# A change to a kernel

A Trainium2 kernel in Tile. Each change is traced through the code before it is run; then its result is given, and at the end why.

## The inputs

From the reference program:

~~~python
D_MODEL = 1024
BATCH = 1
SEQ = 1024
DEPTH = 1
N_META = 16
D_MIX = D_MODEL
D_ATTN = D_MIX // 2
D_CONV = D_MIX - D_ATTN
ATTN_HEADS = 4
HEAD_DIM = D_ATTN // (2 * ATTN_HEADS)
V_HEAD_DIM = 2 * HEAD_DIM
ROPE_DIM = HEAD_DIM // 4
ROPE_THETA = 500000.0
CONV_WIDTH = 31
D_FF = 4 * D_MODEL
Q_BLOCK = 128
EPS = 1e-6
N_Q_COLS = ATTN_HEADS * 2 * HEAD_DIM
N_K_COLS = ATTN_HEADS * 2 * HEAD_DIM
N_V_COLS = ATTN_HEADS * V_HEAD_DIM
N_C_COLS = 2 * D_CONV
D_IN = N_Q_COLS + N_K_COLS + N_V_COLS + N_C_COLS
kernel_name = "hymba_diffattn_conformer_hybrid"
_drawn_inputs = setup_inputs
def setup_inputs(seed: int = 0) -> dict:
    key = jax.random.key(seed)
    ks = jax.random.split(key, 20)
    f = jnp.float32
    n = lambda k, shape, s: (jax.random.normal(k, shape, f) * s).astype(f)
    return {
        "x": n(ks[0], (BATCH, SEQ, D_MODEL), 1.0),
        "meta_tokens": n(ks[1], (N_META, D_MODEL), 1.0),
        "norm1_gain": 1.0 + n(ks[2], (DEPTH, D_MODEL), 0.02),
        "w_in": n(ks[3], (DEPTH, D_MODEL, D_IN), D_MODEL ** -0.5),
        "q_norm_gain": 1.0 + n(ks[4], (DEPTH, HEAD_DIM), 0.02),
        "k_norm_gain": 1.0 + n(ks[5], (DEPTH, HEAD_DIM), 0.02),
        "lambda_q1": n(ks[6], (DEPTH, HEAD_DIM), 0.1),
        "lambda_k1": n(ks[7], (DEPTH, HEAD_DIM), 0.1),
        "lambda_q2": n(ks[8], (DEPTH, HEAD_DIM), 0.1),
        "lambda_k2": n(ks[9], (DEPTH, HEAD_DIM), 0.1),
        "subln_gain": 1.0 + n(ks[10], (DEPTH, V_HEAD_DIM), 0.02),
        "conv_w": n(ks[11], (DEPTH, CONV_WIDTH, D_CONV), CONV_WIDTH ** -0.5),
        "conv_b": n(ks[12], (DEPTH, D_CONV), 0.02),
        "conv_ln_gain": 1.0 + n(ks[13], (DEPTH, D_CONV), 0.02),
        "conv_ln_bias": n(ks[14], (DEPTH, D_CONV), 0.02),
        "w_out": n(ks[15], (DEPTH, D_MIX, D_MODEL), D_MIX ** -0.5),
        "norm2_gain": 1.0 + n(ks[16], (DEPTH, D_MODEL), 0.02),
        "w_up": n(ks[17], (DEPTH, D_MODEL, D_FF), D_MODEL ** -0.5),
        "w_down": n(ks[18], (DEPTH, D_FF, D_MODEL), D_FF ** -0.5),
    }
def setup_inputs(seed=0):
    import zlib
    import numpy as np
    out = dict(_drawn_inputs(seed))
    spreads = {}
    factors = {'norm1_gain': 2.851,
     'q_norm_gain': 6.126,
     'k_norm_gain': 5.251,
     'lambda_q1': 4.294,
     'lambda_k2': 8.0,
     'subln_gain': 5.054,
     'conv_b': 4.123,
     'conv_ln_gain': 6.486,
     'conv_ln_bias': 7.658,
     'norm2_gain': 3.51}
    for name, (base, spread) in spreads.items():
        noise = np.random.default_rng([zlib.crc32(name.encode()), seed]).standard_normal(out[name].shape)
        drawn = base * np.exp(spread * noise) if base else spread * noise
        out[name] = __import__('jax').numpy.asarray(drawn.astype(out[name].dtype))
    for name, factor in factors.items():
        out[name] = (out[name] * factor).astype(out[name].dtype)
    return out
~~~

## The kernel

This version passes the check below. Parts that the changes do not touch are left out, as marked.

~~~python
import math
from contextlib import ExitStack
import concourse.bass as bass
import concourse.tile as tile
from concourse import mybir
from concourse.masks import make_identity
from concourse._compat import with_exitstack
F32 = mybir.dt.float32
F32R = mybir.dt.float32r
BF16 = mybir.dt.bfloat16
AF = mybir.ActivationFunctionType
ALU = mybir.AluOpType
AX = mybir.AxisListType
P = 128
D = 1024
NT = 8
NMETA = 16
NPOS = NMETA + NT * P
NH = 4
HD = 64
TAPS = 31
NF = 4096
EPS = 1e-6
NSLOT = 8
MASKED = -1e30
LATER = -200000
LOOK = 2
UQB = 2
FIN = 3
VPOS = (3,4)
APOSN = (3, 6)
SPOS = (4,6)
VBANK = "ssxxxxxxs"
C0 = -1
W0 = 12
AOUT = (16, 18, 20, 22, 24, 26, 28, 30)
KLAG = 1
YD = (0,2)
LNA = (0,1,2,3,4,5,6,7)
LNS = (0,2)
BLAG = 1
PRI = -150
XPA = (2,)
QG = 3
QDI = 1
WR = 2
W1T = 5
UT = 12
WRB = 2
WSB = 3
WPB = 7
NE = 3
RVB = 4
@with_exitstack
def hybrid_layer_kernel(
    ctx: ExitStack,
    tc: tile.TileContext,
# ... lines 58 to 71 left out
):
    nc = tc.nc
    V, S, T, G = nc.vector, nc.scalar, nc.tensor, nc.gpsimd
    cp = ctx.enter_context(tc.tile_pool(name="cp", bufs=1))
    sp = ctx.enter_context(tc.tile_pool(name="sp", bufs=3))
    big_pool = tc.tile_pool(name="big", bufs=NSLOT, reuse_waits="tile")
    big = big_pool.__enter__()
    dr = ctx.enter_context(tc.tile_pool(name="dr", bufs=1, space=bass.MemoryType.DRAM))
    tr_pool = tc.tile_pool(name="trp", bufs=2, space=bass.MemoryType.PSUM, reuse_waits="tile")
    trp = tr_pool.__enter__()
    ps_a = tc.tile_pool(name="ps_a", bufs=6, space=bass.MemoryType.PSUM, reuse_waits="tile")
    pa = ps_a.__enter__()
    def slot(shape, dt, name):
        return big.tile(shape, dt, tag="slot", name=name)
    def tmp(shape, dt, name):
        return sp.tile(shape, dt, tag="tmp", name=name, bufs=4)
    def small(shape, name, bufs=2):
        return sp.tile(shape, F32, tag=name, name=name, bufs=bufs)
    def tr_bank(name):
        return trp.tile([P, 4, P], F32, tag="tr", name=name)
    RS = G
    warm = cp.tile([P, 1], F32, tag="warm", name="warm")
    G.memset(warm, 0.0)
    S.activation(warm, warm, AF.Exp)
    ident = cp.tile([P, P], F32, tag="ident", name="ident")
    make_identity(nc, ident)
    identb = cp.tile([P, P], BF16, tag="identb", name="identb")
    V.tensor_copy(identb, ident)
    maskb = cp.tile([P, P], BF16, tag="maskb", name="maskb")
# ... lines 101 to 103 left out
    mhalf = cp.tile([P, 8], F32, tag="mhalf", name="mhalf")
    G.memset(mhalf, -0.5)
    def rsqrt_of(dst, ss, eps):
        parts, n = ss.shape
        ms = small([P, 8], "ms", 4)[:parts, :n]
        RS.tensor_scalar(ms, ss, eps, None, ALU.add)
        G.tensor_tensor(out=dst, in0=ms, in1=mhalf[:parts, :n], op=ALU.pow)
    def split(hi, lo, src, eng=None):
        S.activation(hi, src, AF.Copy)
        (eng or V).tensor_tensor(out=lo, in0=src, in1=hi.bitcast(F32), op=ALU.subtract)
    def load_row(w, src, k, gain=None, eng=None):
        raw = sp.tile([P, 512], F32, tag="raw", name="raw", bufs=4)
        nc.sync.dma_start(raw, src[k * P:(k + 1) * P, :])
        if gain is None:
            split(w[:, 0, k, :], w[:, 1, k, :], raw, eng)
        else:
            g = gain[:, k:k + 1]
            S.activation(w[:, 0, k, :], raw, AF.Identity, scale=g)
            V.scalar_tensor_tensor(w[:, 1, k, :], raw, g, w[:, 0, k, :].bitcast(F32), ALU.mult, ALU.subtract)
    def load_half(src, name, gain=None, pool=None):
        w = (pool or wpool[0]).tile([P, 2, 4, 512], F32R, tag="slot", name=name)
        for k in range(4):
            load_row(w, src, k, gain)
        return w
    def load_in(g, pools=(None, None)):
        return [load_half(w_in[512 * hf:512 * hf + 512, 512 * g:512 * g + 512], f"w{g}{hf}",
                          gains[:, 0, 4 * hf:4 * hf + 4], pools[hf]) for hf in range(2)]
    wpool = [None]
    wp_a = tc.tile_pool(name="wp_a", bufs=2, reuse_waits="tile")
    wpool[0] = wp_a.__enter__()
    yt_pool = tc.tile_pool(name="yt_pool", bufs=1, side="right", reuse_waits="tile")
    ytp = yt_pool.__enter__()
    cv_pool = tc.tile_pool(name="cv_pool", bufs=1, side="right", reuse_waits="tile")
    cvp = cv_pool.__enter__()
    xm = cp.tile([P, 8, 48], F32R, tag="xm", name="xm")
    G.memset(xm.bitcast(F32), 0.0)
    mraw = slot([NMETA, D], F32, "mraw")
    nc.sync.dma_start(mraw, meta)
    xs = [slot([P, 4, D], F32, f"xs{g}") for g in range(2)]
    for t in range(2):
        nc.sync.dma_start(xs[0][:, t, :], x[t * P:(t + 1) * P, :])
    gains = cp.tile([P, 2, 8], F32, tag="gains", name="gains")
    nc.sync.dma_start(gains, ngains)
    xT = []
    for c in range(4):
        xT.append(slot([P, 2, 8, 260], F32R, f"xT{c}"))
    def xcol(t):
        return 4 + P * (t % 2)
    def norm_tile(src, parts, dst, t=-1):
        ss = small([P, 1], "ss")
        junk = sp.tile([P, D], BF16, tag="tmp", name="junk", bufs=4)
        S.activation(junk[:parts, :], src, AF.Square, accum_out=ss[:parts])
        rs = small([P, 1], "rs")
        rsqrt_of(rs[:parts], ss[:parts], D * EPS)
        V.tensor_scalar(src, src, rs[:parts, 0:1], D ** 0.5, ALU.mult, ALU.mult)
        for hf in range(2):
            bank = pa.tile([P, 4, P], F32, tag="mm", name="xtr") if t in XPA else tr_bank("xtr")
            for q in range(4):
                k = hf * 4 + q
                T.transpose(bank[:, q, :parts], src[:, k * P:(k + 1) * P], ident[:parts, :parts])
            dst(hf, bank)
    def meta_dst(hf, bank):
        ks = slice(4 * hf, 4 * hf + 4)
        split(xm[:, ks, 0:NMETA], xm[:, ks, 32:32 + NMETA], bank[:, :, :NMETA])
    norm_tile(mraw, NMETA, meta_dst)
# ... lines 169 to 173 left out
    def x_tile(t):
        def tok_dst(hf, bank):
            c0 = xcol(t)
            split(xT[t // 2][:, 0, 4 * hf:4 * hf + 4, c0:c0 + P],
                  xT[t // 2][:, 1, 4 * hf:4 * hf + 4, c0:c0 + P], bank)
        norm_tile(xs[t // 4][:, t % 4, :], P, tok_dst, t)
# ... lines 180 to 182 left out
    for t in range(2, 8):
        nc.sync.dma_start(xs[t // 4][:, t % 4, :], x[t * P:(t + 1) * P, :])
    for t in range(2, 8):
        x_tile(t)
    cvec = cp.tile([P, 4, 4], F32, tag="cvec", name="cvec")
    nc.sync.dma_start(cvec, cols)
    cw = cvp.tile([P, 4, TAPS], F32, tag="cw", name="cw")
    nc.sync.dma_start(cw, taps)
    V.tensor_scalar(cw, cw, 0.5, None, ALU.mult)
    lnh = cp.tile([P, 2, 4], F32, tag="lnh", name="lnh")
    V.tensor_scalar(lnh[:, 0, :], cvec[:, :, 1], 0.5, None, ALU.mult)
    V.tensor_scalar(lnh[:, 1, :], cvec[:, :, 2], 0.5, None, ALU.mult)
    gsub = cp.tile([P, 1], F32, tag="gsub", name="gsub")
    V.tensor_scalar(gsub, cvec[:, 0, 3:4], (1.0 - 0.2) * P ** 0.5, None, ALU.mult)
    gq = tmp([P, HD], F32, "gq")
    gk = tmp([P, HD], F32, "gk")
    nc.sync.dma_start(gq, q_gain.partition_broadcast(P))
    nc.sync.dma_start(gk, k_gain.partition_broadcast(P))
    rtab = tmp([P, 9, 2, 8], F32, "rtab")
    nc.sync.dma_start(rtab, rope)
    tab_pool = tc.tile_pool(name="tab_pool", bufs=1, side="right", reuse_waits="tile")
    tbp = tab_pool.__enter__()
    qtab = tbp.tile([P, 9, 2, 16], F32, tag="qtab", name="qtab")
    ktab = tbp.tile([P, 9, 2, 16], F32, tag="ktab", name="ktab")
# ... lines 207 to 213 left out
    gqk = cp.tile([P, HD], F32, tag="gqk", name="gqk")
    V.memset(gqk, 1.0)
    V.tensor_tensor(out=gqk[:, 16:], in0=gq[:, 16:], in1=gk[:, 16:], op=ALU.mult)
    V.tensor_scalar(gqk[:, 16:], gqk[:, 16:], HD ** 0.5, None, ALU.mult)
    lraw = tmp([P, 4, HD], F32, "lraw")
    nc.sync.dma_start(lraw, lams.partition_broadcast(P))
    lpr = tmp([P, 2, HD], F32, "lpr")
    V.tensor_tensor(out=lpr, in0=lraw[:, 0:2, :], in1=lraw[:, 2:4, :], op=ALU.mult)
    lsum = cp.tile([P, 2], F32, tag="lsum", name="lsum")
    V.tensor_reduce(lsum, lpr, axis=AX.X, op=ALU.add)
    lexp = cp.tile([P, 2], F32, tag="lexp", name="lexp")
    S.activation(lexp, lsum, AF.Exp)
    nlam = cp.tile([P, 1], F32, tag="nlam", name="nlam")
    V.tensor_tensor(out=nlam, in0=lexp[:, 1:2], in1=lexp[:, 0:1], op=ALU.subtract)
    V.tensor_scalar(nlam, nlam, -(0.8 - 0.6 * math.exp(-0.3 * 0)), None, ALU.add)
    NK = NPOS // 2
    KO = NMETA // 2
    csum = cvp.tile([P, 4, 15], F32, tag="csum", name="csum")
    V.tensor_tensor(out=csum, in0=cw[:, :, 30:1:-2], in1=cw[:, :, 29::-2], op=ALU.add)
    cb2 = cvp.tile([P, 4], F32, tag="cb2", name="cb2")
    V.tensor_scalar(cb2, cvec[:, :, 0], 2.0, None, ALU.mult)
    yt = ytp.tile([P, 4, NPOS], F32, tag="yt", name="yt")
    def fir(dst, src, k0, tap, n, bias, ka, kb):
        if bias is None:
            S.activation(dst[:, ka - k0:kb - k0], src[:, ka:kb], AF.Copy, scale=tap(0))
        else:
            S.activation(dst[:, ka - k0:kb - k0], src[:, ka:kb], AF.Identity, bias=bias, scale=tap(0))
        for d in range(1, n):
            lo = max(ka, d)
            o = dst[:, lo - k0:kb - k0]
            V.scalar_tensor_tensor(o, src[:, lo - d:kb - d], tap(d), o, ALU.mult, ALU.add)
    cab = {}
    def conv_taps(j, ka, kb, which):
        hb = yt[:, j, :].rearrange("p (s k) -> p s k", s=2)
        def even(d):
            return cw[:, j, TAPS - 1 - 2 * d:TAPS - 2 * d]
        def odd(d):
            return cw[:, j, TAPS - 2 - 2 * d:TAPS - 1 - 2 * d]
        def both(d):
            return csum[:, j, d:d + 1] if d < 15 else even(d)
        with tc.high_priority(offset=LATER):
            if ka == 0:
                cab[j] = [cvp.tile([P, NK - KO + o], F32, tag=n, name=n) for n, o in (("ca", 0), ("cb", 1), ("cc", 0))]
# ... lines 257 to 261 left out
            if "c" in which:
                xs_ = cvp.tile([P, NK], F32, tag="cx", name="cx")
# ... lines 264 to 268 left out
                V.tensor_tensor(out=y[:, :, 1], in0=cc, in1=cb[:, 1:], op=ALU.subtract)
    def three(ps, st, mv, first, last, more=False):
        T.matmul(ps, st[0], mv[0], start=first, stop=False, skip_group_check=more)
        T.matmul(ps, st[0], mv[1], start=False, stop=False, skip_group_check=more)
        T.matmul(ps, st[1], mv[0], start=False, stop=last, skip_group_check=more)
    for jp in range(2):
        if jp == 0:
            wu.append(load_in(4, (big, big)))
            wk_ = load_in(1, (big, None))
        w = wu[jp]
        order = [(0, 0), (0, 1)] if jp == 0 else []
        order += [(c, jj) for jj in range(2) for c in range(4) if (c, jj) not in order]
        for c, jj in order:
            pu = []
            for ag in range(2):
                ps = pa.tile([P, 512], F32, tag="mm", name="pu")[:, :260]
                f0 = 256 * jj + P * ag
                for k in range(8):
                    wk = w[k // 4]
                    three(ps, (wk[:, 0, k % 4, f0:f0 + P], wk[:, 1, k % 4, f0:f0 + P]),
                          (xT[c][:, 0, k, :], xT[c][:, 1, k, :]), k == 0, k == 7)
                pu.append(ps)
            th = tmp([P, 260], F32, "th")
            S.activation(th, pu[1], AF.Tanh, scale=0.5)
            for n0, n1, k0 in ((4, 260, KO + P * c), (0, 4, 2 * c)):
# ... lines 294 to 299 left out
    def proj(w, t, bank=None):
        if bank is None:
            bank = pa.tile([P, 512], F32, tag="mm", name="pq")
        if t is None:
            for k in range(8):
                wk = w[k // 4]
                for part in range(2):
                    T.matmul(bank[:48, :], xm[:, k, :], wk[:, part, k % 4, :],
                             start=k == 0 and part == 0, stop=k == 7 and part == 1)
            both = tmp([P, 512], F32, "pm")[:NMETA, :]
            S.activation(both, bank[32:32 + NMETA, :], AF.Copy)
            V.tensor_tensor(out=both, in0=both, in1=bank[:NMETA, :], op=ALU.add)
            return both
        for k in range(8):
            c0 = xcol(t)
            st = (xT[t // 2][:, 0, k, c0:c0 + P], xT[t // 2][:, 1, k, c0:c0 + P])
            wk = w[k // 4]
            three(bank, st, (wk[:, 0, k % 4, :], wk[:, 1, k % 4, :]), k == 0, k == 7)
        return bank
    def sumsq(ps, n):
        ss = small([P, 8], "ss8")
        for g in range(8):
            junk = sp.tile([P, HD], BF16, tag="junk", name="junk3", bufs=2)
            S.activation(junk[:n], ps[:, g * HD:(g + 1) * HD], AF.Square, accum_out=ss[:n, g:g + 1])
        return ss
    def rope_inplace(v, tab, tt, n):
        m1 = tmp([P, 2, 8, 2, 8], F32, "rot")
        V.tensor_tensor(out=m1[:n].rearrange("p a g h d -> p a g (h d)"),
                        in0=v[:, :, 0:16].unsqueeze(1).broadcast_to([n, 2, 8, 16]),
                        in1=tab[:n, tt].unsqueeze(2).broadcast_to([n, 2, 8, 16]), op=ALU.mult)
        V.tensor_tensor(out=v[:, :, 0:16].rearrange("p g (h d) -> p g h d", h=2),
                        in0=m1[:n, 0], in1=m1[:n, 1, :, ::-1, :], op=ALU.add)
    kst = [slot([P, 4, NPOS], F32R, f"kst{hp}") for hp in range(2)]
    kpend = []
    kn_pool = tc.tile_pool(name="kn_pool", bufs=2, side="right", reuse_waits="tile")
    knp = kn_pool.__enter__()
    def k_front(tt):
        n = NMETA if tt == 0 else P
        ps = proj(wk_, None if tt == 0 else tt - 1)
        ss = sumsq(ps, n)
        rk = small([P, 8], "rk")
        rsqrt_of(rk[:n], ss[:n], HD * EPS)
        kn = knp.tile([P, 512], F32, tag="kn", name="kn", bufs=KLAG + 1)[:n]
        kv = kn.rearrange("p (g d) -> p g d", d=HD)
        V.tensor_tensor(out=kv, in0=ps.rearrange("p (g d) -> p g d", d=HD),
                        in1=rk[:n].unsqueeze(2).broadcast_to([n, 8, HD]), op=ALU.mult)
        rope_inplace(kv, ktab, tt, n)
        return tt, kn
    def k_back(tt, kn):
        n = NMETA if tt == 0 else P
        c0 = 0 if tt == 0 else NMETA + P * (tt - 1)
        for hp in range(2):
            kt = knp.tile([P, 2, 4, HD], F32R, tag="kt", name="kt", bufs=2)[:n]
            src = kn.rearrange("p (a h c d) -> p a h c d", a=2, h=2, c=2)[:, hp]
            split(kt[:, :, 0::3, :], kt[:, :, 1:3, :], src)
            bank = tr_bank("ktr")
            ktf = kt.bitcast(F32).rearrange("p h b d -> p (h b d)")
            for q in range(4):
                T.transpose(bank[:, q, :n], ktf[:, q * P:(q + 1) * P], ident[:n, :n])
            S.activation(kst[hp][:, :, c0:c0 + n], bank[:, :, :n], AF.Copy)
    for tt in range(9 + KLAG):
        if tt < 9:
            kpend.append(k_front(tt))
        if tt >= KLAG:
            k_back(*kpend.pop(0))
    kn_pool.__exit__(None, None, None)
    wq_ = load_in(0, (None, big))
    qs = slot([P, NT, 512], F32, "qs")
    r8 = cp.tile([P, NT, 8], F32, tag="r8", name="r8")
    for t in range(NT):
# ... lines 370 to 373 left out
        V.tensor_tensor(out=qv, in0=ps.rearrange("p (g d) -> p g d", d=HD),
                        in1=gqk.unsqueeze(1).broadcast_to([P, 8, HD]), op=ALU.mult)
# ... lines 376 to 381 left out
    ps_b = tc.tile_pool(name="ps_b", bufs=2, space=bass.MemoryType.PSUM, reuse_waits="tile")
    pb = ps_b.__enter__()
    st_pool = tc.tile_pool(name="st_pool", bufs=1, side="right", reuse_waits="tile")
    stp = st_pool.__enter__()
    def xbank(name):
        return pb.tile([P, 4, P], F32, tag="x", name=name, bufs=2).rearrange("p a b -> p (a b)")
    def vbank(t):
        if VBANK[t] == "x":
            return xbank("pv")
        return pb.tile([P, 1024], F32, tag="s", name="pv")[:, :512]
    state = {}
    def conv_norm(t):
        cs = slice(t * P, (t + 1) * P)
        if t in LNS:
            bank = pb.tile([P, 8, P], F32, tag="s", name="ctrs")[:, 0:4, :]
# ... lines 397 to 413 left out
    def conv_act(hf, j):
        if j == 0:
            mc.append(slot([P, 2, 4, 512], F32R, f"mc{hf}"))
        bank = tr_bank("ctr2")
        for q in range(4):
            t = 4 * hf + q
            T.transpose(bank[:, q, :], yt[:, j, t * P:(t + 1) * P], ident)
        flat = bank.rearrange("p a b -> p (a b)")
        y = tmp([P, 512], F32, "y")
        if j < YD[hf]:
            V.tensor_scalar(y, flat, lnh[:, 0, j:j + 1], lnh[:, 1, j:j + 1], ALU.mult, ALU.add)
        else:
            S.activation(y, flat, AF.Identity, bias=lnh[:, 1, j:j + 1], scale=lnh[:, 0, j:j + 1])
        th = tmp([P, 512], F32, "th2")
        S.activation(th, y, AF.Tanh)
        V.scalar_tensor_tensor(y, th, 1.0, y, ALU.add, ALU.mult)
# ... lines 430 to 432 left out
    def qstack(i, h, pool=None):
        qt = sp.tile([P, 2, 2, 2, HD], F32R, tag="raw", name="qt", bufs=4)
# ... lines 435 to 443 left out
        bank = pb.tile([P, 4, P], F32, tag="x", name="qtr", bufs=2)
        for q in range(4):
            T.transpose(bank[:, q, :], qtf[:, q * P:(q + 1) * P], ident)
        uq = pool.tile([P, 4, P], F32R, tag=f"uq{h}", name=f"uq{h}") if pool else ap.tile([P, 4, P], F32R, tag="uq", name="uq", bufs=UQB)
        S.activation(uq, bank, AF.Copy)
        return uq, bank
    def scores(i, h, uq, bank, pool=None):
        nkeys = NMETA + P * (i + 1)
        n = 4 * (7 - i) + h
        if n < 2:
            pt = pool.tile([P, 2, NPOS], F32, tag=f"pt{n}", name=f"pt{n}")
        elif n % 3 == 2:
            pt = ap.tile([P, 2, NPOS], F32, tag="pt", name="pt", bufs=1)
        else:
            pt = late_pools["pt"].tile([P, 2, NPOS], F32, tag="pt", name="pt", bufs=2)
# ... lines 459 to 461 left out
        def score(ps, c, k0, k1):
            kt = kst[h // 2][:, 2 * (h % 2) + c, :]
            diag = k1 == nkeys
            T.matmul(ps, uq[:, c, :], kt[:, k0:k1], start=True, stop=False)
            T.matmul(ps, uq[:, 2 + c, :], kt[:, k0:k1], start=False, stop=not diag)
            if diag:
                T.matmul(ps[:, k1 - k0 - P:k1 - k0], identb, maskb, start=False, stop=True)
        if nkeys <= 512:
            sps = pb.tile([P, 2, 512], F32, tag="s", name="sps")[:, :, :nkeys]
# ... lines 471 to 481 left out
        for c in range(2):
# ... lines 483 to 491 left out
            sps = pb.tile([P, 1024], F32, tag="s", name="sps")
# ... lines 493 to 515 left out
    def mix(i, h, pt, l1):
# ... lines 517 to 522 left out
        u = ap.tile([P, 2, 9, P], F32R, tag="u", name="u")
        first = (i + 2) % 4 or 4
        groups = [list(range(first))] + [list(range(b, b + 4)) for b in range(first, i + 2, 4)]
        for grp in groups:
# ... lines 527 to 533 left out
    def values(i, h, u):
        if h == 0:
            state["osb"] = tmp([P, NH, P], F32, "osb")
            state["oss"] = small([P, NH], "oss")
        osb, oss = state["osb"], state["oss"]
        ops = pb.tile([P, 4, P], F32, tag="x", name="ops", bufs=2).rearrange("p a b -> p (a b)")[:, :256]
        for b in range(i + 2):
            vb = (vs[(b - 1) // 4][:, (b - 1) % 4] if b else vm)[:, h]
            T.matmul(ops, u[:, 0, b, :], vb.rearrange("p a e -> p (a e)"), start=b == 0, stop=False)
            T.matmul(ops[:, 0:P], u[:, 1, b, :], vb[:, 0, :], start=False, stop=b == i + 1)
        ob = ap.tile([P, P], F32, tag="ob", name="ob")
        S.activation(ob, ops[:, P:2 * P], AF.Copy)
        V.tensor_tensor(out=osb[:, h, :], in0=ops[:, 0:P], in1=ob, op=ALU.add)
        S.activation(ob, osb[:, h, :], AF.Square, accum_out=oss[:, h:h + 1])
    def finish(i, osb, oss):
        if i % 4 == 3:
            ma[i // 4] = (aux if i == 7 else big).tile([P, 2, NH, 512], F32R, tag="slot", name=f"ma{i // 4}")
        r0 = small([P, NH], "r0")
        V.reciprocal(r0, l0s[:, i, :])
        V.tensor_tensor(out=oss, in0=oss, in1=r0, op=ALU.mult)
        V.tensor_tensor(out=oss, in0=oss, in1=r0, op=ALU.mult)
        sr = small([P, NH], "sr")
        rsqrt_of(sr, oss, P * EPS)
        V.tensor_tensor(out=sr, in0=sr, in1=r0, op=ALU.mult)
        V.tensor_tensor(out=osb, in0=osb, in1=sr.unsqueeze(2).broadcast_to([P, NH, P]), op=ALU.mult)
# ... lines 559 to 561 left out
        mt = ma[i // 4]
        cs = slice((i % 4) * P, (i % 4) * P + P)
        S.activation(mt[:, 0, :, cs], bank, AF.Identity, scale=gsub[:, 0:1])
        V.scalar_tensor_tensor(mt[:, 1, :, cs], bank, gsub[:, 0:1], mt[:, 0, :, cs].bitcast(F32),
                               ALU.mult, ALU.subtract)
    def wout(e, nh, rows):
        if 0 in rows:
            state[e, nh] = big.tile([P, 2, 4, 512], F32R, tag="slot", name=f"wo{e}{nh}")
        for k in rows:
            load_row(state[e, nh], w_out[512 * e:512 * e + 512, 512 * nh:512 * nh + 512], k,
                     eng=G)
    def half_out(pool, m, w, t):
        if pool is pb:
            ps = pb.tile([P, 4, P], F32, tag="x", name="po", bufs=2).rearrange("p a b -> p (a b)")
        else:
            ps = pool.tile([P, 512], F32, tag="mm", name="po")
        cs = slice((t % 4) * P, (t % 4) * P + P)
        src = m[t // 4]
        for e in range(4):
            three(ps, (src[:, 0, e, cs], src[:, 1, e, cs]), (w[:, 0, e, :], w[:, 1, e, :]), e == 0, e == 3)
        return ps
    cvo = {}
    def conv_out(t, nh):
        if t == 0 and (1, nh) not in state:
            wout(1, nh, range(4))
        ps = half_out(pb, mc, state[1, nh], t)
        xr = sp.tile([P, 512], F32, tag="raw", name="xr", bufs=4)
        nc.sync.dma_start(xr, x[t * P:(t + 1) * P, 512 * nh:512 * nh + 512])
        st = tmp([P, 512], F32, "cvo")
        V.tensor_tensor(out=st, in0=xr, in1=ps, op=ALU.add)
        cvo[t, nh] = dr.tile([P, 512], F32, tag=f"cvo{t}{nh}", name=f"cvo{t}{nh}")
        nc.sync.dma_start(cvo[t, nh], st)
    h2d = [dr.tile([P, D], F32, tag=f"h2d{t}", name=f"h2d{t}") for t in range(NT)]
    h2t = {}
    ssq = cp.tile([P, NT, 2], F32, tag="ssq", name="ssq")
    rs2 = cp.tile([P, NT], F32, tag="rs2", name="rs2")
    def attn_out(pool, t, nh, keep=None):
        if keep is None:
            hs = tmp([P, 512], F32, "hs")
        else:
            hs = keep.tile([P, 512], F32, tag="ut", name="h2k", bufs=UT)
            h2t.setdefault(t, []).append(hs)
        nc.sync.dma_start(hs, cvo[t, nh])
        ps = half_out(pool, ma, state[0, nh], t)
        V.tensor_tensor(out=hs, in0=hs, in1=ps, op=ALU.add)
        nc.sync.dma_start(h2d[t][:, 512 * nh:512 * nh + 512], hs)
        S.activation(ps, hs, AF.Square, scale=D ** -0.5, accum_out=ssq[:, t, nh:nh + 1])
        if nh:
            ms = small([P, 8], "ms", 4)[:, :1]
            G.tensor_scalar(ms, ssq[:, t, 0:1], ssq[:, t, 1:2], EPS, ALU.add, ALU.add)
            G.tensor_tensor(out=rs2[:, t:t + 1], in0=ms, in1=mhalf[:, :1], op=ALU.pow)
    uqs, pend = [], []
    for t in range(NT):
        ps = proj(wv_, t, vbank(t))
        if t % 4 == 0:
            vs.append(slot([P, 4, NH, 2, P], F32R, f"vs{t // 4}"))
        dst = vs[t // 4][:, t % 4]
        pv = ps.rearrange("p (h e) -> p h e", h=NH)
# ... lines 620 to 629 left out
        for h in range(2):
            if t == SPOS[h]:
                uqs.append(qstack(7, h, stp))
                pend.append(scores(7, h, *uqs.pop(0), stp))
    psm = proj(wv_, None, vbank(NT))
    wp_a.__exit__(None, None, None)
    at_pool = tc.tile_pool(name="at_pool", bufs=2, reuse_waits="tile")
    ap = at_pool.__enter__()
    vm = ap.tile([P, NH, 2, P], F32R, tag="vm", name="vm", bufs=1)
# ... lines 639 to 642 left out
    for k, (t, nh) in enumerate([(t, nh) for nh in range(2) for t in range(NT)]):
        fill_at.setdefault(C0 + k, []).append((conv_out, t, nh))
    for k in range(8):
        fill_at.setdefault(W0 + k // WR, []).append((wout, 0, k // 4, [k % 4]))
    for k, n in enumerate(AOUT):
        fill_at.setdefault(n, []).append((attn_out, pb, 7 - k // 2, k % 2))
    mixed, done, aux = [], [], None
    late_pools = {}
    def ahead(n):
        for m in [n + LOOK + 1] if n else [2, 3]:
            if m < len(units):
                uqs.append(qstack(*units[m]))
        if n + LOOK < len(units):
            pend.append(scores(*units[n + LOOK], *uqs.pop(0)))
    for h in range(2):
        if SPOS[h] >= NT:
            uqs.append(qstack(7, h, stp))
            pend.append(scores(7, h, *uqs.pop(0), stp))
    for n in range(-1, len(units) + BLAG):
        if n < 0:
# ... lines 663 to 666 left out
        if n != 1:
            ahead(n)
        if n == 0 and APOSN[1] >= NT:
            for j in range(4):
                conv_act(1, j)
        if n < len(units):
            mixed.append(mix(*units[n], *pend.pop(0)))
        if n == 1:
            st_pool.__exit__(None, None, None)
            yt_pool.__exit__(None, None, None)
            aux_pool = tc.tile_pool(name="aux", bufs=1, side="right", reuse_waits="tile")
            aux = aux_pool.__enter__()
            ap2 = tc.tile_pool(name="ap2", bufs=2, reuse_waits="tile")
            late_pools["pt"] = ap2.__enter__()
            ahead(1)
        if n >= BLAG:
            i, h = units[n - BLAG]
            values(i, h, mixed.pop(0))
            if h == NH - 1:
                done.append((n + FIN, i, state["osb"], state["oss"]))
            if done and (n >= done[0][0] or n - BLAG == len(units) - 1):
                finish(*done.pop(0)[1:])
        with tc.high_priority(offset=PRI):
# ... lines 690 to 694 left out
    ps_c = tc.tile_pool(name="ps_c", bufs=6, space=bass.MemoryType.PSUM, reuse_waits="tile")
    pcm = ps_c.__enter__()
    aux_pool.__exit__(None, None, None)
    up_pool = tc.tile_pool(name="up_pool", bufs=1, reuse_waits="tile")
    up = up_pool.__enter__()
    NG = NF // 256
    def col(t):
        return P * (t % 4)
    def cell(name, tag="ut", bufs=UT):
        return up.tile([P, 4, P], F32, tag=tag, name=name, bufs=bufs)
    def row(name, tag="ut", bufs=UT):
        return up.tile([P, 512], F32, tag=tag, name=name, bufs=bufs)
    def halves(hi, lo, src, eng=None):
        S.activation(hi, src, AF.Copy)
        (eng or V).tensor_tensor(out=lo, in0=src, in1=hi.bitcast(F32), op=ALU.subtract)
    def sub(eng, out, a, b):
        eng.tensor_tensor(out=out, in0=a, in1=b, op=ALU.subtract)
    def add(eng, out, a, b):
        eng.tensor_tensor(out=out, in0=a, in1=b, op=ALU.add)
    hn = {}
    hraw = slot([P, 2, 4, 512], F32, "hraw")
    def normed(t):
        if t in h2t:
            hv = h2t[t]
        else:
            h2 = up.tile([P, D], F32, tag="wr", name="h2t", bufs=WRB)
            nc.sync.dma_start(h2, h2d[t])
            hv = h2[:, :512], h2[:, 512:]
        banks = []
        for kf in range(2):
            xn = sp.tile([P, 512], F32, tag="raw", name="xn", bufs=4)
            V.tensor_scalar(xn, hv[kf], rs2[:, t:t + 1], None, ALU.mult)
            bank = pcm.tile([P, 4, P], F32, tag="mm", name="htr")
            for q in range(4):
                T.transpose(bank[:, q, :], xn[:, q * P:(q + 1) * P], ident)
            banks.append(bank)
        return banks
    def operand(name):
        hn[name] = slot([P, 2, 4, 512], F32R, "hn" + name)
    def parts(name, t):
        return hn[name][:, 0, :, col(t):col(t) + P], hn[name][:, 1, :, col(t):col(t) + P]
    def norm_first(t):
        for j, (name, bank) in enumerate(zip(("11", "21"), normed(t))):
            if t == 7:
                operand(name)
            S.activation(hraw[:, j, :, col(t):col(t) + P], bank, AF.Copy)
            halves(*parts(name, t), bank)
    def norm_second(t):
        if t == 3:
            for name in ("t2", "t4", "t3", "t1", "22"):
                operand(name)
        r11, r21 = [hraw[:, j, :, col(t):col(t) + P] for j in range(2)]
        b12, b22 = normed(t)
        t1, t2, t3, t4 = [cell(n) for n in ("t1", "t2", "t3", "t4")]
        sub(V, t1, b12, r11)
        sub(V, t2, b22, t1)
        halves(*parts("t2", t), t2)
        sub(V, t4, t2, r21)
        halves(*parts("t4", t), t4)
        sub(V, t3, t2, r11)
        halves(*parts("t3", t), t3)
        halves(*parts("t1", t), t1)
        halves(*parts("22", t), b22)
    wu = {}
    def wload(g, j, n):
        r = up.tile([P, 4, n], F32, tag="wr", name="wr", bufs=WRB, padded_shape=[P, 4, 256])
        nc.sync.dma_start(r, w_up[512 * j:512 * j + 512, 256 * g:256 * g + n].rearrange("(k p) f -> p k f", p=P))
        if n == P:
            G.tensor_tensor(out=r, in0=r, in1=gains[:, 1, 4 * j:4 * j + 4].unsqueeze(2).broadcast_to([P, 4, P]), op=ALU.mult)
        for k in range(4) if n > P else ():
            S.activation(r[:, k, :], r[:, k, :], AF.Copy, scale=gains[:, 1, 4 * j + k:4 * j + k + 1])
        return r
    def wpair(g, n, v, eng=None):
        pair = up.tile([P, 2, 4, P], F32R, tag="wp", name="wp", bufs=WPB)
        wu[g, n] = pair[:, 0], pair[:, 1]
        halves(*wu[g, n], v, eng)
    def prep_early(g):
        wpair(g, 1, wload(g, 0, P), G)
        wpair(g, 2, wload(g, 1, P), G)
    def up_prep(g):
        l1, l2 = [wload(g, j, 256) for j in range(2)]
        l11, l21, l12, l22 = l1[:, :, :P], l1[:, :, P:], l2[:, :, :P], l2[:, :, P:]
        if g >= NE:
            wpair(g, 1, l11)
            wpair(g, 2, l12)
        s1, s2, s4 = [cell(n, "ws", WSB) for n in ("s1", "s2", "s4")]
        add(V, s1, l21, l22)
        sub(V, s2, s1, l11)
        wpair(g, 6, s2)
        wpair(g, 4, l22)
        wpair(g, 5, s1)
        sub(V, l21, l11, l21)
        wpair(g, 7, l21)
        sub(V, s4, l12, s2)
        wpair(g, 3, s4)
    XOF = {1: "11", 2: "21", 3: "22", 4: "t4", 5: "t1", 6: "t2", 7: "t3"}
    def up_product(g, n, ps, first):
        hi, lo = wu.pop((g, n))
        mv = hn[XOF[n]]
        for k in range(4):
            three(ps, (hi[:, k, :], lo[:, k, :]), (mv[:, 0, k, :], mv[:, 1, k, :]), first and k == 0, k == 3, not first)
    def bank(name):
        return pcm.tile([P, 512], F32, tag="mm", name=name)
    def snap(ps):
        r = sp.tile([P, 512], F32, tag="raw", name="sn", bufs=4)
        S.activation(r, ps, AF.Copy)
        return r
    def relu2(c):
        S.activation(c, c, AF.Relu)
        S.activation(c, c, AF.Square)
    asp = {(n, b): dr.tile([P, 4, 512], F32, tag=f"as{n}{b}", name=f"as{n}{b}") for b in range(4) for n in range(1, 8)}
    wsp = {(n, b): dr.tile([P, 4, 512], F32, tag=f"ws{n}{b}", name=f"ws{n}{b}") for b in range(4) for n in range(4, 8)}
    def down_sums(g, after):
        r = slot([P, 2, 2, D], F32, "wdr")
        V.tensor_copy(r[:, 0, 0, 0:1], after[:, 0:1])
        nc.sync.dma_start(r, w_down[256 * g:256 * g + 512, :].rearrange("(q j p) n -> p q j n", j=2, p=P))
        r11, r12, r21, r22 = [r[:, :, j, 512 * k:512 * k + 512] for j in range(2) for k in range(2)]
        sub(V, r11, r12, r11)
        sub(V, r12, r22, r12)
        sub(V, r22, r22, r11)
        sub(V, r21, r22, r21)
        for n, v in ((6, r22), (4, r21), (7, r12), (5, r11)):
            nc.sync.dma_start(wsp[n, g // 4][:, g % 4:g % 4 + 2, :], v)
    def up_last(st):
        g, s2, pw, a = st
        up_product(g, 3, pw, False)
        a21 = row("a21")
        add(V, a21, s2, pw)
        relu2(a21)
        a11, a12, a22 = a
        s1, s2, s4 = [tmp([P, 512], F32, n) for n in ("as1", "as2", "as4")]
        add(V, s1, a21, a22)
        sub(V, s2, s1, a11)
        sub(V, a21, a11, a21)
        sub(V, s4, a12, s2)
        for n, v in ((1, a11), (2, a12), (4, a22), (5, s1), (6, s2), (7, a21), (3, s4)):
            if n > 1 or g >= NE:
                nc.sync.dma_start(asp[n, g // 4][:, g % 4, :], v)
    es = [dr.tile([P, 512], F32, tag=f"es{g}", name=f"es{g}") for g in range(NE)]
    def up_early(g):
        px = bank("px")
        up_product(g, 1, px, True)
        s1 = row("s1")
        S.activation(s1, px, AF.Copy)
        nc.sync.dma_start(es[g], s1)
        up_product(g, 2, px, False)
        a11 = row("a11")
        S.activation(a11, px, AF.Relu)
        S.activation(a11, a11, AF.Square)
        nc.sync.dma_start(asp[1, g // 4][:, g % 4, :], a11)
    late = [(7 - k // 2, k % 2) for k in range(len(AOUT), 16)]
    def late_out(n):
        for _ in range(n):
            tn = late.pop(0)
            attn_out(pcm, *tn, keep=up)
    prep_early(0)
    for t in (7, 6):
        norm_first(t)
    late_out(2)
    for t in (5, 4):
        norm_first(t)
    prep_early(1)
    late_out(2)
    up_early(0)
    prep_early(2)
    late_out(2)
    norm_second(3)
    up_early(1)
    late_out(2)
    norm_second(2)
    norm_second(1)
    up_prep(0)
    norm_second(0)
    for g in range(3, NE):
        prep_early(g)
        up_early(g - 1)
    up_early(NE - 1)
    sums_at = {(8 * k) // 5: 2 * k for k in range(8)}
    held = None
    for g in range(NG):
        if g < NE:
            s1, a11 = row("s1"), row("a11")
            nc.sync.dma_start(s1, es[g])
            nc.sync.dma_start(a11, asp[1, g // 4][:, g % 4, :])
        else:
            px = bank("px")
            up_product(g, 1, px, True)
            s1 = snap(px)
            py = bank("py")
            up_product(g, 2, py, True)
            a11 = row("a11")
            add(V, a11, s1, py)
            relu2(a11)
        if held:
            up_last(held)
        if g >= NE:
            up_product(g, 6, px, False)
            s2 = snap(px)
        else:
            px = bank("px")
            up_product(g, 6, px, True)
            s2 = sp.tile([P, 512], F32, tag="raw", name="sn", bufs=4)
            add(V, s2, s1, px)
        if g + 1 < NG:
            up_prep(g + 1)
        pz = bank("pz")
        up_product(g, 4, pz, True)
        a12 = row("a12")
        S.activation(a12, pz, AF.Copy)
        pw = bank("pw")
        up_product(g, 5, pw, True)
        a22 = row("a22")
        S.activation(a22, pw, AF.Copy)
        up_product(g, 7, px, False)
        if g >= NE:
            sub(V, a12, px, a12)
            add(V, a22, a22, px)
        else:
            sub(V, a12, s1, a12)
            add(V, a22, a22, s1)
            add(V, a12, a12, px)
            add(V, a22, a22, px)
        relu2(a12)
        relu2(a22)
        held = g, s2, pw, (a11, a12, a22)
        if g in sums_at:
            down_sums(sums_at[g], s2)
        if g == NG - 1:
            gate = a22
    up_last(held)
    up_pool.__exit__(None, None, None)
    ps_c.__exit__(None, None, None)
    tr_pool.__exit__(None, None, None)
    pd = ctx.enter_context(tc.tile_pool(name="ps_d", bufs=4, space=bass.MemoryType.PSUM, reuse_waits="tile"))
    dn_pool = tc.tile_pool(name="dn_pool", bufs=1, reuse_waits="tile")
    dn = dn_pool.__enter__()
    kept = {n: dn.tile([P, 4, 512], F32, tag=f"kept{n}", name=f"kept{n}") for n in range(3)}
    def weights(n, b):
        if n > 3:
            return wsp[n, b]
        j, k = ((0, 0), (1, 0), (1, 1))[n - 1]
        rows = w_down[1024 * b:1024 * b + 1024, 512 * k:512 * k + 512]
        return rows.rearrange("(q j p) n -> j p q n", j=2, p=P)[j]
    def split_block(v):
        pair = slot([P, 2, 4, 512], F32R, "pair")
        halves(pair[:, 0], pair[:, 1], v)
        return pair[:, 0], pair[:, 1]
    def hrow(i, k, m):
        t = (7, 6, 5, 4)[m] - 4 * i
        hr = dn.tile([P, 512], F32, tag="hr", name="hr", bufs=6)
        nc.sync.dma_start(hr, h2d[t][:, 512 * k:512 * k + 512])
        return hr
    def result(i, k, m, v, ps):
        t = (7, 6, 5, 4)[m] - 4 * i
        add(V, v, v, ps)
        nc.sync.dma_start(out[t * P:(t + 1) * P, 512 * k:512 * k + 512], v)
    banks = {}
    def down_done(n, m):
        x, y = banks["px", m], banks.get(("py", m))
        k0, k1, k2 = [kept[i][:, m, :] for i in range(3)]
        if n == 1:
            add(V, k0, hrow(0, 0, m), x)
        elif n == 2:
            result(0, 0, m, k0, y)
        elif n == 6:
            add(V, k1, hrow(0, 1, m), x)
        elif n == 4:
            sub(V, k0, hrow(1, 0, m), y)
        elif n == 7:
            add(V, k2, hrow(1, 1, m), x)
            result(1, 0, m, k0, x)
        elif n == 5:
            result(1, 1, m, k2, y)
        else:
            result(0, 1, m, k1, y)
    step = 0
    for n in (1, 2, 6, 4, 7, 5, 3):
        which = "px" if n in (1, 6, 7) else "py"
        fresh = n not in (6, 7, 3)
        for b in range(4):
            if step < 2:
                raw = slot([P, 2, 4, 512], F32, "rv")
                wv, av = raw[:, 0], raw[:, 1]
                if step:
                    V.tensor_copy(wv[:, 0, 0:1], gate[:, 0:1])
                    V.tensor_copy(av[:, 0, 0:1], gate[:, 0:1])
            else:
                wv, av = [dn.tile([P, 4, 512], F32, tag="rv", name="rv", bufs=RVB) for _ in range(2)]
            nc.sync.dma_start(wv, weights(n, b))
            nc.sync.dma_start(av, asp[n, b])
            wh, wl = split_block(wv)
            ah, al = split_block(av)
            for m in range(4):
                if b == 0 and fresh:
                    banks[which, m] = pd.tile([P, 512], F32, tag=which, name=which)
                ps = banks[which, m]
                c = 3 - m
                cs = slice(c * P, (c + 1) * P)
                for q in range(4):
                    three(ps, (ah[:, q, cs], al[:, q, cs]), (wh[:, q, :], wl[:, q, :]),
                          fresh and b == 0 and q == 0, b == 3 and q == 3, not fresh)
                if b == 3:
                    down_done(n, m)
# ... lines 998 to 1000 left out
def kernel(**inputs):
# ... lines 1002 to 1035 left out
    ]
    nc = bacc.Bacc("TRN2", target_bir_lowering=False, num_devices=1, dynamic_dma_scratch_size=512)
    arrays, args = {}, []
    for name, a in arrs:
        a = np.ascontiguousarray(a)
        arrays[f"in_{name}"] = a
        args.append(nc.dram_tensor(f"in_{name}", a.shape, mybir.dt.from_np(a.dtype), kind="ExternalInput").ap())
    args.append(nc.dram_tensor("out_0", (NT * P, D), F32, kind="ExternalOutput").ap())
# ... lines 1044 to 1048 left out
~~~

## The check

Each version is built for the chip and then run in the instruction-level simulator with its race detector on. The run must end, and the outputs must be finite and agree with the reference within bounds. A version can fail by a data race, a semaphore race, a deadlock, NaN or inf, wrong values, a read of memory that it has not written, or a refusal by the build. The simulator fills memory that was never written with NaN and refuses most reads of bytes that still belong to an earlier tile. Tile gives a tile its slot at its first write; tiles of one tag take their slots in the order in which the code first writes them, while other ready work may be reordered; a deadlock over slots is found when the kernel is built.

## Change 1, to the kernel above

~~~diff
--- before.py
+++ after.py
@@ -45,9 +45,9 @@
 QDI = 1
 WR = 2
 W1T = 5
-UT = 12
-WRB = 2
-WSB = 3
+UT = 8
+WRB = 4
+WSB = 4
 WPB = 7
 NE = 3
 RVB = 4
@@ -739,22 +739,33 @@
                 operand(name)
             S.activation(hraw[:, j, :, col(t):col(t) + P], bank, AF.Copy)
             halves(*parts(name, t), bank)
+    scr = []
     def norm_second(t):
         if t == 3:
-            for name in ("t2", "t4", "t3", "t1", "22"):
-                operand(name)
-        r11, r21 = [hraw[:, j, :, col(t):col(t) + P] for j in range(2)]
+            scr.append(slot([P, 2, 4, 512], F32, "scr"))
+            operand("t2")
+            operand("22")
+        r11, t1, t2 = [v[:, :, col(t):col(t) + P] for v in (hraw[:, 0], scr[0][:, 0], scr[0][:, 1])]
         b12, b22 = normed(t)
-        t1, t2, t3, t4 = [cell(n) for n in ("t1", "t2", "t3", "t4")]
         sub(V, t1, b12, r11)
         sub(V, t2, b22, t1)
         halves(*parts("t2", t), t2)
-        sub(V, t4, t2, r21)
-        halves(*parts("t4", t), t4)
-        sub(V, t3, t2, r11)
-        halves(*parts("t3", t), t3)
-        halves(*parts("t1", t), t1)
         halves(*parts("22", t), b22)
+    def norm_third():
+        for name in ("t4", "t1", "t3"):
+            operand(name)
+            for c in (256, 0):
+                cs = slice(c, c + 256)
+                r11, r21, t1, t2 = [v[:, :, cs] for v in (hraw[:, 0], hraw[:, 1], scr[0][:, 0], scr[0][:, 1])]
+                hi, lo = hn[name][:, 0, :, cs], hn[name][:, 1, :, cs]
+                if name == "t4":
+                    sub(V, r21, t2, r21)
+                    halves(hi, lo, r21)
+                elif name == "t1":
+                    halves(hi, lo, t1)
+                else:
+                    sub(V, t2, t2, r11)
+                    halves(hi, lo, t2)
     wu = {}
     def wload(g, j, n):
         r = up.tile([P, 4, n], F32, tag="wr", name="wr", bufs=WRB, padded_shape=[P, 4, 256])
@@ -777,16 +788,20 @@
         if g >= NE:
             wpair(g, 1, l11)
             wpair(g, 2, l12)
-        s1, s2, s4 = [cell(n, "ws", WSB) for n in ("s1", "s2", "s4")]
+        s1, s2 = [cell(n, "ws", WSB) for n in ("s1", "s2")]
         add(V, s1, l21, l22)
         sub(V, s2, s1, l11)
         wpair(g, 6, s2)
+        yield
         wpair(g, 4, l22)
+        yield
         wpair(g, 5, s1)
+        yield
         sub(V, l21, l11, l21)
         wpair(g, 7, l21)
-        sub(V, s4, l12, s2)
-        wpair(g, 3, s4)
+        yield
+        sub(V, s2, l12, s2)
+        wpair(g, 3, s2)
     XOF = {1: "11", 2: "21", 3: "22", 4: "t4", 5: "t1", 6: "t2", 7: "t3"}
     def up_product(g, n, ps, first):
         hi, lo = wu.pop((g, n))
@@ -815,21 +830,6 @@
         sub(V, r21, r22, r21)
         for n, v in ((6, r22), (4, r21), (7, r12), (5, r11)):
             nc.sync.dma_start(wsp[n, g // 4][:, g % 4:g % 4 + 2, :], v)
-    def up_last(st):
-        g, s2, pw, a = st
-        up_product(g, 3, pw, False)
-        a21 = row("a21")
-        add(V, a21, s2, pw)
-        relu2(a21)
-        a11, a12, a22 = a
-        s1, s2, s4 = [tmp([P, 512], F32, n) for n in ("as1", "as2", "as4")]
-        add(V, s1, a21, a22)
-        sub(V, s2, s1, a11)
-        sub(V, a21, a11, a21)
-        sub(V, s4, a12, s2)
-        for n, v in ((1, a11), (2, a12), (4, a22), (5, s1), (6, s2), (7, a21), (3, s4)):
-            if n > 1 or g >= NE:
-                nc.sync.dma_start(asp[n, g // 4][:, g % 4, :], v)
     es = [dr.tile([P, 512], F32, tag=f"es{g}", name=f"es{g}") for g in range(NE)]
     def up_early(g):
         px = bank("px")
@@ -847,31 +847,31 @@
         for _ in range(n):
             tn = late.pop(0)
             attn_out(pcm, *tn, keep=up)
-    prep_early(0)
+    late_out(2)
     for t in (7, 6):
         norm_first(t)
     late_out(2)
     for t in (5, 4):
         norm_first(t)
+    prep_early(0)
     prep_early(1)
+    late_out(2)
+    norm_second(3)
     late_out(2)
     up_early(0)
     prep_early(2)
-    late_out(2)
-    norm_second(3)
+    norm_second(2)
     up_early(1)
-    late_out(2)
-    norm_second(2)
+    preps = [up_prep(g) for g in range(2)]
+    for p in preps:
+        next(p)
     norm_second(1)
-    up_prep(0)
     norm_second(0)
-    for g in range(3, NE):
-        prep_early(g)
-        up_early(g - 1)
-    up_early(NE - 1)
-    sums_at = {(8 * k) // 5: 2 * k for k in range(8)}
-    held = None
-    for g in range(NG):
+    up_early(2)
+    for p in preps:
+        next(p)
+    norm_third()
+    def group(g):
         if g < NE:
             s1, a11 = row("s1"), row("a11")
             nc.sync.dma_start(s1, es[g])
@@ -885,8 +885,7 @@
             a11 = row("a11")
             add(V, a11, s1, py)
             relu2(a11)
-        if held:
-            up_last(held)
+        yield
         if g >= NE:
             up_product(g, 6, px, False)
             s2 = snap(px)
@@ -895,33 +894,65 @@
             up_product(g, 6, px, True)
             s2 = sp.tile([P, 512], F32, tag="raw", name="sn", bufs=4)
             add(V, s2, s1, px)
-        if g + 1 < NG:
-            up_prep(g + 1)
+        yield
         pz = bank("pz")
         up_product(g, 4, pz, True)
         a12 = row("a12")
         S.activation(a12, pz, AF.Copy)
+        yield
         pw = bank("pw")
         up_product(g, 5, pw, True)
         a22 = row("a22")
         S.activation(a22, pw, AF.Copy)
+        yield
         up_product(g, 7, px, False)
-        if g >= NE:
+        if g < NE:
+            sub(V, a12, s1, a12)
+            add(V, a12, a12, px)
+            add(V, a22, a22, s1)
+        else:
             sub(V, a12, px, a12)
-            add(V, a22, a22, px)
-        else:
-            sub(V, a12, s1, a12)
-            add(V, a22, a22, s1)
-            add(V, a12, a12, px)
-            add(V, a22, a22, px)
+        add(V, a22, a22, px)
         relu2(a12)
         relu2(a22)
-        held = g, s2, pw, (a11, a12, a22)
+        if g == NG - 1:
+            gate.append(a22)
+        yield
+        up_product(g, 3, pw, False)
+        a21 = row("a21")
+        add(V, a21, s2, pw)
+        relu2(a21)
+        s1, s2, s4 = [tmp([P, 512], F32, n) for n in ("as1", "as2", "as4")]
+        add(V, s1, a21, a22)
+        sub(V, s2, s1, a11)
+        sub(V, a21, a11, a21)
+        sub(V, s4, a12, s2)
+        for n, v in ((1, a11), (2, a12), (4, a22), (5, s1), (6, s2), (7, a21), (3, s4)):
+            if n > 1 or g >= NE:
+                nc.sync.dma_start(asp[n, g // 4][:, g % 4, :], v)
         if g in sums_at:
-            down_sums(sums_at[g], s2)
-        if g == NG - 1:
-            gate = a22
-    up_last(held)
+            down_sums(sums_at[g], a21)
+        yield
+    sums_at = {(8 * k) // 5: 2 * k for k in range(8)}
+    gate = []
+    run = [group(g) for g in range(NG)]
+    for k in range(5):
+        for g in range(2):
+            next(run[g])
+            if k and k < 4:
+                next(preps[g], None)
+        if k == 2:
+            list(up_prep(2))
+    for g in range(2, NG):
+        next(run[g])
+        for p in range(0 if g == 2 else g - 1, g):
+            next(run[p])
+        next(run[g])
+        if g + 1 < NG:
+            list(up_prep(g + 1))
+        for _ in range(3):
+            next(run[g])
+    next(run[NG - 1])
     up_pool.__exit__(None, None, None)
     ps_c.__exit__(None, None, None)
     tr_pool.__exit__(None, None, None)
@@ -976,8 +1007,8 @@
                 raw = slot([P, 2, 4, 512], F32, "rv")
                 wv, av = raw[:, 0], raw[:, 1]
                 if step:
-                    V.tensor_copy(wv[:, 0, 0:1], gate[:, 0:1])
-                    V.tensor_copy(av[:, 0, 0:1], gate[:, 0:1])
+                    V.tensor_copy(wv[:, 0, 0:1], gate[0][:, 0:1])
+                    V.tensor_copy(av[:, 0, 0:1], gate[0][:, 0:1])
             else:
                 wv, av = [dn.tile([P, 4, 512], F32, tag="rv", name="rv", bufs=RVB) for _ in range(2)]
             nc.sync.dma_start(wv, weights(n, b))
~~~

### Trace

1. The diff, hunk by hunk.
- Constants: tag "ut" goes from 12 to 8 buffers, "wr" from 2 to 4, "ws" from 3 to 4. Per partition that is 24+8+6 = 38 KiB before and 16+16+8 = 40 KiB after.
- `norm_second`/`norm_third`: a new big-slot tile `scr` holds t1 and t2. Operands t4, t1, t3 are formed later in 256-column halves.
- `up_prep`: becomes a generator with four yields, and s4 is formed in place in s2.
- `up_last`: removed, its body moved to the end of the generator `group`.
- Opening order: `late_out`, `prep_early`, `up_early`, `norm_*` are rearranged.
- Group loop: groups 0 and 1 run interleaved, then g = 2..15. `gate` becomes a list.
- Down phase: reads `gate[0]`.

2. Big slots (8). Does `norm_third` need nine? First-write order is hraw, 11, 21, scr, t2, 22, t4, t1, t3. At t3, the other eight are held. t3's first write is `S.activation(hi, src, AF.Copy)` for c = 256. hraw's last reader is the c = 0 `sub(V, t2, t2, r11)`, which needs nothing of t3 and touches columns 0..255, while the blocked copy reads columns 256..511. As ready work it can go ahead and free hraw for t3. This closes if dependencies are kept by the bytes actually touched. A later wdr takes scr's slot.

3. Earlier in the opening, ma0, wo00 and wo01 are still held with hraw, 11, 21. scr and t2 fill slots 7 and 8, and "22" waits for the last `late_out(2)` (t = 0). That call needs two PSUM "mm" banks of six and two "ut" rows. The eight `h2k` rows exactly fill UT = 8, so the t = 0 rows are available without any release. This wait ends.

4. "ut" in the opening after that: `up_early(0)` needs two rows, which `norm_second(3)` frees by reading both h2k halves of t = 3. `up_early(1)` follows `norm_second(2)`, and `up_early(2)` follows `norm_second(1)` and `norm_second(0)`. Each pair has its release ahead of it in code order.

5. Does the arithmetic of the moved pieces hold? t4 = t2 − r21 is formed in hraw's r21 before t3 = t2 − r11 overwrites t2, and t1 is copied unchanged. In `up_prep`, s2 is read by `wpair(g, 6, s2)` before `sub(V, s2, l12, s2)`. The values match the old formulas.

6. Generators. `preps[0]` advances to 6, then 4 after `up_early(2)`; at k = 1, 2, 3 it yields 5, 7, 3, the last ending with the default None. `group` has six yields: loads, 6, 4, 5, 7, 3. k = 0..4 takes groups 0 and 1 through five of them, including product 7. Every `wu.pop` finds its pair.

7. "wr", "ws" and "wp" at k = 2, `list(up_prep(2))`. l1 of groups 0 and 1 are done after pair 7, giving two wr slots. s1 of both are done after pair 5, giving two ws slots. In wp, live are (0,5), (1,5), (0,7), (1,7); (2,6), (2,4), (2,5) make seven. (2,7) and (2,3) wait for product 5 of groups 0 and 1, which wait on no later pair. Then (0,3), (1,3) follow product 7. No cycle here.

8. PSUM "mm", six banks: px0, px1, pz0, pz1, pw0, pw1. The pz pair is freed by its `AF.Copy`. Six suffice.

9. "ut" in the paired groups. Do eight rows suffice? First writes in code order:
- k = 0: s1_0, a11_0, s1_1, a11_1 (4 held).
- k = 2: a12_0, a12_1 (6).
- k = 3: a22_0, a22_1 (8 = UT).
- k = 4: `sub(V, a12, s1, a12)` and `add(V, a22, a22, s1)` are the last reads of s1_0 and s1_1. Held: a11, a12, a22 of both groups = 6.

10. Next is g = 2. The loop's first statement is `next(run[g])`. Since 2 < NE = 3 it takes `s1, a11 = row("s1"), row("a11")`, both written by DMA. They take the two freed rows, so 8 are held again: a11_0, a12_0, a22_0, a11_1, a12_1, a22_1, s1_2, a11_2.

11. Only then does `for p in range(0 if g == 2 else g - 1, g): next(run[p])` run group 0's tail: `a21 = row("a21")`, first written by `add(V, a21, s2, pw)`. This is a ninth "ut" row. Which of the eight can be released without it?
- a22_0: read by `add(V, s1, a21, a22)`, which needs a21_0.
- a11_0: read by `sub(V, s2, s1, a11)` and `sub(V, a21, a11, a21)`, after a21_0.
- a12_0: read by `sub(V, s4, a12, s2)`, where s2 follows from a21_0.
- a11_1, a12_1, a22_1: the same readers in group 1, behind a21_1, whose first write comes after a21_0's in the tag.
- s1_2: last read by `sub(V, a12, s1, a12)` of group 2, needing a12_2, a later "ut" row.
- a11_2: read in group 2's tail, after a21_2, also later.
None is releasable.

12. Can reordering escape it? Letting a21_0 be written before s1_2 would leave only seven held. But tiles of one tag are first written in code order, and s1_2 and a11_2 precede a21_0. Nor could s1_2 wait, since the order puts it first. The cycle is a21_0 → a slot → readers of a21_0 (or of later rows).

13. Would the rest run? For g ≥ 3, s1 is a `snap` in "raw" and only a11 is a "ut" row, so at the tail of the one previous group 3 + 1 rows are held and a21 fits. The fault is confined to g = 2, on every schedule. `gate[0]` is filled at g = 15 before its reader.

14. Other candidates: the space growth is 2 KiB and the total cannot be formed from the printed lines. Step 2's reliance on the c = 0 subtraction moving ahead would, if it failed, also be a slot deadlock. The certain fault is the "ut" cycle of step 11, which should be found when the kernel is built. Forecast: deadlock.

Verdict before the run: it deadlocks (chance of passing: 4 in 100).

### Result

The version deadlocked.

~~~text
DeadlockException: Deadlock detected!
Tile a21_6695 (needed by I-6696, InstTensorTensor from kernel.py::713) is waiting for a slot of tag 'ut' of pool 'up_pool' (bufs=8); all of that tag's slots are held by a11_6487, a11_6491, a11_6680, a12_6543, a12_6562, a22_6614, a22_6633, s1_6679.
Tile wr_7290 (needed by I-7291, InstDMACopy from kernel.py::772) is waiting for a slot of tag 'wr' (without tag= or offset=, a tile's tag is its name) of pool 'up_pool' (bufs=4); all of that tag's slots are held by wr_6942, wr_6948, wr_7116, wr_7122.
Tile py_6882 (needed by I-6883, InstMatmult from kernel.py::271) is waiting for a slot of tag 'mm' of pool 'ps_c' (bufs=6); all of that tag's slots are held by pw_6601, pw_6620, pw_6832, px_6763, px_6867, pz_6817.
Tile sn_6940 (needed by I-6941, InstActivation from kernel.py::815) is waiting for a slot of tag 'raw' of pool 'sp' (bufs=4); all of that tag's slots are held by sn_6507, sn_6525, sn_6776, sn_6880.
Tile wp_6957 (needed by I-6958, InstActivation from kernel.py::708) is waiting for a slot of tag 'wp' (without tag= or offset=, a tile's tag is its name) of pool 'up_pool' (bufs=7); all of that tag's slots are held by wp_6598, wp_6793, wp_6803, wp_6806, wp_6810, wp_6814, wp_6954.
If the tiles on a line above must be live at the same time, raise bufs= for their tag or give some of them another tag.
  line 1075, in kernel: with tile.TileContext(nc, schedule_with_timeline_sim=True) as tc:
~~~

## Trying a fix

Step 11 found this fault: `a21_6695` is group 0's a21, and the eight `ut` holders are its list, with `s1_6679` and `a11_6680` of group 2. The other lines queue behind it. Both tails must precede group 2's loads; that needs no ninth row.

~~~diff
--- before.py
+++ after.py
@@ -937,5 +937,5 @@
     gate = []
     run = [group(g) for g in range(NG)]
-    for k in range(5):
+    for k in range(6):
         for g in range(2):
             next(run[g])
@@ -946,5 +946,5 @@
     for g in range(2, NG):
         next(run[g])
-        for p in range(0 if g == 2 else g - 1, g):
+        for p in range(max(g - 1, 2), g):
             next(run[p])
         next(run[g])
~~~

At k = 5 six rows are held, so a21_0 and a21_1 make eight, and group 2's rows follow releases. Group 2 then runs no earlier tail, and group 3 runs group 2's, so each generator still advances six times. up_pool stays at 68 KiB, equal to dn_pool, which likely stands in the same place. The risk is a fault that the deadlock hid, such as a `wdr` slot, but scr's slot frees without any tail. Chance of passing: 87 in 100.

The patched version passed the check.

The run confirms that the build ends and the outputs pass; the patched version was not run on a chip. The patch cures the cycle. It gives up group 2's loads ahead of the first two tails, and it orders more than needed. "Both tails must precede group 2's loads" is false: with group 0's tail first, five rows are held after those loads, so a21_1 still fits.

## Why change 1 failed

The rule that decides it is among the stated build rules: tiles of one tag are first written in code order, so a tail's new row cannot overtake the rows that group 2 fetched before it.

In the earlier kernel `up_last(held)` carried one group over. Its three rows, the next group's two loaded rows and a21 made six, within UT = 12. The change carried two groups over and lowered UT to 8.

On a chip. The build stops while the instructions are being ordered, so no program exists and nothing reaches a chip.

The trace in hindsight. Steps 9 to 12 decided it: six rows, then eight, then a ninth that no release can serve.

One detail in step 11 is false: s1_2 "last read by `sub(V, a12, s1, a12)`". In the g < NE branch the last read is `add(V, a22, a22, s1)`, so it needs a22_2 as well, also a later "ut" row; the conclusion stands.

The doubt of steps 2 and 14, the ninth big slot for t3, is settled for this check: the patched version leaves `norm_third` unchanged and builds. Step 2 had rested on a guess about dependency tracking by bytes. The space doubt closes likewise, with the change's pool sizes kept.

To carry over. When loop bodies become interleaved generators, count the live rows of each tag at the trip where a new group starts before the older groups' tails, including rows fetched early but read only later. Compare that count plus the tail's own new row with the tag's buffers. An excess is a deadlock only where no held row can be released by work that needs neither the new row nor a later row of the tag.
